# A change to a kernel

A Trainium2 kernel in Tile for eight cores. Each change is traced through the code before it is run; then its result is given, and at the end why.

## The inputs

From the reference program:

~~~python
D_MODEL = 1024
BATCH = 1
SEQ = 256
DEPTH = 2
CTX_LEN = 256
GRID_W = 64
EPS = 1e-6
CONV_W = D_MODEL // 4
CONV_K = 31
MLSTM_DH = 64
MLSTM_W = D_MODEL // 4
MLSTM_HEADS = MLSTM_W // MLSTM_DH
MLSTM_CHUNK = 64
DIFF_DH = 64
DIFF_DV = 2 * DIFF_DH
DIFF_W = D_MODEL // 2
DIFF_HEADS = DIFF_W // DIFF_DV
MIX_W = CONV_W + MLSTM_W + DIFF_W
Q_BLOCK = 128
ROPE_BASE = 10000.0
AXIS_ROT = DIFF_DH // 2
IN_SIZES = (2 * CONV_W, MLSTM_W, MLSTM_W, MLSTM_W, MLSTM_W, 4 * MLSTM_HEADS, 2 * DIFF_HEADS * DIFF_DH, 2 * DIFF_HEADS * DIFF_DH, DIFF_W)
IN_W = sum(IN_SIZES)
PEER_HEADS = 8
PEER_DK = 128
N_KEYS = 128
N_EXPERTS = N_KEYS * N_KEYS
PEER_TOPK = 16
TOKEN_BLOCK = 128
kernel_name = "hybrid_conv_mlstm_diffattn_peer_block"
_drawn_inputs = setup_float32
def setup_float32(seed: int = 0) -> dict:
    key = jax.random.key(0)
    ks = jax.random.split(key, 24)
    f32 = jnp.float32
    def nrm(k, shape, scale):
        return jax.random.normal(k, shape, f32) * scale
    gate_offset = jnp.array([0.0, 3.0, 0.0, 3.0], f32)[None, :, None]
    return {
        "x": nrm(ks[0], (BATCH, SEQ, D_MODEL), 1.0),
        "c": nrm(ks[1], (BATCH, D_MODEL), 1.0),
        "ctx": nrm(ks[2], (BATCH, CTX_LEN, D_MODEL), 1.0),
        "c_ctx": nrm(ks[3], (D_MODEL,), 1.0),
        "ada_w": nrm(ks[4], (DEPTH, D_MODEL, 6 * D_MODEL), 0.5 * D_MODEL ** -0.5),
        "ada_b": nrm(ks[5], (DEPTH, 6 * D_MODEL), 0.02),
        "norm1_g": 1.0 + nrm(ks[6], (DEPTH, D_MODEL), 0.02),
        "norm2_g": 1.0 + nrm(ks[7], (DEPTH, D_MODEL), 0.02),
        "w_in": nrm(ks[8], (DEPTH, D_MODEL, IN_W), D_MODEL ** -0.5),
        "conv_w": nrm(ks[9], (DEPTH, CONV_K, 1, CONV_W), CONV_K ** -0.5),
        "conv_b": nrm(ks[10], (DEPTH, CONV_W), 0.02),
        "conv_ln_g": 1.0 + nrm(ks[11], (DEPTH, CONV_W), 0.02),
        "conv_ln_b": nrm(ks[12], (DEPTH, CONV_W), 0.02),
        "mlstm_gate_b": gate_offset + nrm(ks[13], (DEPTH, 4, MLSTM_HEADS), 0.5),
        "mlstm_norm_g": 1.0 + nrm(ks[14], (DEPTH, MLSTM_DH), 0.02),
        "diff_lambda": nrm(ks[15], (DEPTH, 4, DIFF_DH), 0.1),
        "diff_norm_g": 1.0 + nrm(ks[16], (DEPTH, DIFF_DV), 0.02),
        "w_out": nrm(ks[17], (DEPTH, MIX_W, D_MODEL), MIX_W ** -0.5),
        "peer_wq": nrm(ks[18], (DEPTH, D_MODEL, PEER_HEADS * PEER_DK), D_MODEL ** -0.5),
        "peer_keys": nrm(ks[19], (DEPTH, PEER_HEADS, 2, N_KEYS, PEER_DK // 2), (PEER_DK // 2) ** -0.5),
        "peer_u": nrm(ks[20], (DEPTH, N_EXPERTS, D_MODEL), D_MODEL ** -0.5),
        "peer_v": nrm(ks[21], (DEPTH, N_EXPERTS, D_MODEL), PEER_HEADS ** -0.5),
        "final_g": 1.0 + nrm(ks[22], (D_MODEL,), 0.02),
    }
def setup_float32(seed=0):
    import zlib
    import numpy as np
    out = dict(_drawn_inputs(seed))
    spreads = {}
    factors = {'norm1_g': 5.138,
     'norm2_g': 4.378,
     'conv_b': 7.519,
     'conv_ln_g': 8.0,
     'conv_ln_b': 8.0,
     'mlstm_norm_g': 8.0,
     'diff_lambda': 8.0,
     'diff_norm_g': 7.298,
     'final_g': 2.828}
    for name, (base, spread) in spreads.items():
        noise = np.random.default_rng([zlib.crc32(name.encode()), seed]).standard_normal(out[name].shape)
        drawn = base * np.exp(spread * noise) if base else spread * noise
        out[name] = jnp.asarray(drawn.astype(out[name].dtype))
    for name, factor in factors.items():
        out[name] = (out[name] * factor).astype(out[name].dtype)
    return out
def setup_inputs():
    return {k: jnp.asarray(v).astype(jnp.bfloat16) for k, v in setup_float32(0).items()}
~~~

## The kernel

This version passes the check below. Parts that the changes do not touch are left out, as marked.

~~~python
import math
import numpy as np
import ml_dtypes
from concourse import mybir
import concourse.bass as bass
from concourse.kernels.custom_comms.mesh import (
    tile_mesh_allgather_device,
    tile_mesh_alltoall_device,
)
A = mybir.AluOpType
AF = mybir.ActivationFunctionType
AX = mybir.AxisListType
f32 = mybir.dt.float32
bf = mybir.dt.bfloat16
f16 = mybir.dt.float16
i32 = mybir.dt.int32
# ... lines 17 to 31 left out
def host_consts():
    c = {}
    fl = np.zeros((8, 128, 40), np.float32)
    em = np.zeros((8, 128, 128), np.float32)
    mk = np.zeros((8, 128, 2, 256), np.float32)
    p = np.arange(128)
    for r in range(8):
# ... lines 39 to 48 left out
        em[r] = (p[:, None] % 32 == p[None, :] % 32) * (p[None, :] // 32 == r % 4)
        for j in range(2):
            src = 128 * j + p[:, None]
# ... lines 52 to 83 left out
def bc(ap, shape):
    return ap.to_broadcast(shape)
# ... lines 86 to 88 left out
def _kernel(tc, ins, outs):
    nc = tc.nc
    V, S, T, G = nc.vector, nc.scalar, nc.tensor, nc.gpsimd
    hc = host_consts()
    con = {k: nc.inline_tensor(v, name="cst_" + k) for k, v in hc.items()}
    ld = nc.sync.dma_start
    with tc.sbuf_pool(name="cp", bufs=1) as C, tc.sbuf_pool(name="wp", bufs=1) as W, \
            tc.sbuf_pool(name="fp", bufs=12) as F, tc.sbuf_pool(name="mp", bufs=4) as M, \
            tc.psum_pool(name="pp", bufs=8) as PS:
        def ps(dt=f32, w=512):
            return PS.tile([128, w], dt, name="ps", tag="ps", bufs=6)
        def pu(dt=f32, w=512):
            return PS.tile([128, w], dt, name="pu", tag="pu", bufs=2)
        def fr(dt=f32, w=512):
            return F.tile([128, w], dt, name="fr", tag="fr")
        def sm(w, dt=f32):
            nb = w * (4 if dt in (f32, i32) else 2)
            return M.tile([128, w], dt, name="sm%d" % nb, tag="sm%d" % nb)
        def wt(shape, dt, name, tag, bufs=None):
            return W.tile(shape, dt, name=name, tag=tag, **({"bufs": bufs} if bufs else {}))
        opened = []
        def begin(dsts):
            cm = tc.collective(replica_groups=RG, shared_outs=dsts, sems=len(dsts))
            opened.append((cm, cm.__enter__(), dsts))
# ... lines 113 to 124 left out
        def mod_begin(l):
            modT[l] = C.tile([128, 48, 2], f32, name="modT%d" % l)
            begin([modT[l][:].rearrange("p (r c) v -> p r (c v)", r=8)])
# ... lines 128 to 143 left out
        ld(out=xin[0:32, :], in_=ins["ctx"][0, :, :])
        ld(out=xin[32:64, :], in_=ins["x"][0, :, :])
# ... lines 146 to 151 left out
        eps = C.tile([128, 1], f32, name="eps")
# ... lines 153 to 155 left out
        onesb = C.tile([128, 128], bf, name="onesb")
# ... lines 157 to 159 left out
        RO = {}
# ... lines 161 to 167 left out
        G.dma_start(out=abr[:], in_=ins["ada_b"][:, :].rearrange("l (k p) -> (l k) p", p=128))
# ... lines 169 to 174 left out
        G.dma_start(out=rows[64:66, 0:32], in_=ins["conv_b"][:, :])
        RO["cb"] = 64
        G.dma_start(out=rows[96:98, 0:64], in_=ins["mlstm_norm_g"][:, :])
# ... lines 178 to 181 left out
        def load_win(l):
            w = wt([128, 8, NWC], bf, "win", "win")
            wi = ins["w_in"]
            def part(c0, start, n, reps=1, step=0):
                if reps == 1:
                    src = wi[l, :, bass.ds(start, n) if not isinstance(start, int) else slice(start, start + n)]
                    ld(out=w[:, :, c0:c0 + n], in_=src.rearrange("(k p) c -> p k c", p=128))
                else:
                    src = wi[l, :, bass.ds(start, reps * step)].rearrange("(k p) (z c) -> p k z c", p=128, z=reps)
# ... lines 191 to 203 left out
        win_rest = load_win(0)
        wifs = [None, None]
        def make_wif(l):
            tg = fr()
            tv = tg[:, 0:256].rearrange("p (k q c) -> p k q c", q=2, c=16)
            for q in range(2):
                V.tensor_tensor(tv[:, :, q], wins[l][:, :, 544:560],
                                bc(fl[:, 6 + 16 * q:22 + 16 * q].unsqueeze(1), [128, 8, 16]), A.mult)
            ws = sm(16)
            V.tensor_reduce(ws[:].rearrange("p (k q) -> p k q", q=2), tv, AX.X, A.add)
            wif = wt([128, 8, 128], bf, "wif", "wif")
            G.tensor_copy(wif[:].rearrange("p k (q c) -> p k q c", q=2),
                          bc(ws[:].rearrange("p (k q) -> p k q", q=2).unsqueeze(3), [128, 8, 2, 64]))
            wifs[l] = wif
        pkt = C.tile([128, 1054], f32, name="pkt")
        fl = pkt[:, 0:40]
# ... lines 220 to 222 left out
        em = pkt[:, 734:798].bitcast(bf)
        mkt = pkt[:, 798:1054].bitcast(bf).rearrange("p (j t) -> p j t", j=2)
        def after(ap):
            return lambda dst: G.tensor_copy(dst, ap)
# ... lines 227 to 231 left out
        wo = [None, None]
# ... lines 233 to 262 left out
        UT = [None, None]
# ... lines 264 to 266 left out
        def u_load(l, upto):
            while uld[l] < min(upto, 16):
                i = uld[l]
                st = M.tile([128, 1024], bf, name="ust", tag="ust", bufs=3)
                ld(out=st[:], in_=ins["peer_u"][l, 128 * i:128 * i + 128, :])
                ust[l, i] = st[:]
                uld[l] += 1
        def u_load4(l, tag, gate=None):
            i = uld[l]
            st = wt([128, 4, 1024], bf, "ustx", tag)
# ... lines 277 to 285 left out
        def u_fill(l, n, engs="VS"):
            for _ in range(n):
                i = unext[l]
                if i >= 16:
                    return
                if UT[l] is None:
                    UT[l] = wt([128, 8, 2048], bf, "UT", "UT")
                u_load(l, i + 1)
                unext[l] += 1
                ahead = uld[l] - unext[l]
                pt = pu(bf, 1024)
                for k in range(8):
                    T.transpose(pt[:, 128 * k:128 * k + 128], ust[l, i][:, 128 * k:128 * k + 128], ident[:])
                dst = UT[l][:, :, 128 * i:128 * i + 128]
                src = pt[:].rearrange("p (k j) -> p k j", k=8)
                if engs[i % len(engs)] == "V":
                    V.tensor_copy(dst, src)
                else:
                    S.activation(dst, src, AF.Copy)
                if ahead < 3:
                    u_load(l, i + 4)
        cp_ = pu(bf, 1024)
        T.transpose(cp_[:, 0:16], crow[:], ident[0:16, 0:16])
        cT = C.tile([128, 16], f32, name="cT")
        V.tensor_copy(cT[:], cp_[:, 0:16])
        abT = C.tile([128, 12], f32, name="abT")
        sg = C.tile([128, 16], f32, name="sg")
        S.activation(sg[:], cT[:], AF.Exp, scale=-1.0)
# ... lines 314 to 316 left out
        s4 = C.tile([128, 4, 8], f16, name="s4")
# ... lines 318 to 320 left out
        xT = C.tile([128, 2, 8, 32], f32, name="xT")
        xp = pu(bf, 1024)
        for k in range(8):
            T.transpose(xp[:, 64 * k:64 * k + 64], xin[:, 128 * k:128 * k + 128], ident[0:64, 0:64])
        V.tensor_copy(xT[:].rearrange("p h k u -> p k h u"), xp[:, 0:512].rearrange("p (k h u) -> p k h u", k=8, h=2))
        ion = C.tile([128, 128], i32, name="ion")
# ... lines 327 to 334 stand in the diff
        G.memset(bd[64:128, 64:128], 1.0)
        UB = C.tile([128, 2, 284], f16, name="UB")
        G.memset(UB[:], 0.0)
        w1 = C.tile([64, 512], f32, name="w1")
        G.memset(w1[32:64, :], 1.0)
        w2 = C.tile([64, 512], f32, name="w2")
        G.memset(w2[0:32, :], 1.0 / 32)
        vS = C.tile([128, 4, 65], f16, name="vS")
        G.memset(vS[:], 1.0)
        id16 = C.tile([128, 128], f16, name="id16")
        G.tensor_copy(id16[:], ident[:])
        vec = C.tile([128, 98], f32, name="vec")
        def vcol(key, l, n):
            return vec[:, RO[key] + l * n:RO[key] + (l + 1) * n]
        def rsq(out, in_, scale, n):
            t = sm(n)
            S.activation(t[:], in_, AF.Ln, scale=scale, bias=eps[:])
            S.activation(out, t[:], AF.Exp, scale=-0.5)
        def pstat(xv, nh, eng="S"):
            NT = 32 * nh
            sq = fr(bf, 1024)
# ... lines 356 to 364 left out
            rs = sm(64)
# ... lines 366 to 371 left out
        def mod_mm(l):
            pm = pu()
            for ct in range(6):
                for k in range(8):
                    T.matmul(pm[:, 4 * ct:4 * ct + 4], lhsT=ada[l, k // 4][:, k % 4, 128 * ct:128 * ct + 128],
                             rhs=s4[:, :, k], start=(k == 0), stop=(k == 7))
            mod = modc[l]
            pv = pm[:, 0:24].rearrange("p (c v) -> p c v", v=4)
            V.tensor_tensor(mod[:], pv[:, :, 0:2], bc(abT[:, 6 * l:6 * l + 6].unsqueeze(2), [128, 6, 2]), A.add)
            V.tensor_tensor(mod[:], pv[:, :, 2:4], mod[:], A.add)
            gather([mod[:].rearrange("p c v -> p (c v)")])
# ... lines 383 to 386 left out
        def make_A(l, which=(0, 1)):
            for q, (nm, lst, m) in enumerate((("n1", A1, 1), ("n2", A2, 4))):
                if q not in which:
                    continue
                t = C.tile([128, 2, 8], f32, name="A_%s%d" % (nm, l))
                V.scalar_tensor_tensor(t[:], mchunk(l, m), 1.0, bc(vcol(nm, l, 8).unsqueeze(1), [128, 2, 8]),
# ... lines 393 to 399 left out
        ap_ = pu(bf, 1024)
        T.transpose(ap_[:, 0:12], abr[:], ident[0:12, 0:12])
        V.tensor_copy(abT[:], ap_[:, 0:12])
        mod_mm(0)
# ... lines 404 to 418 stand in the diff
        begin([hTt[0, hf][:, :, a].rearrange("p r k u -> p r (k u)") for a in range(2) for hf in range(2)])
        V.tensor_copy(rows[64:66, 32:128].rearrange("p (g c) -> p g c", g=3), bc(rows[64:66, 0:32].unsqueeze(1), [2, 3, 32]))
        V.tensor_copy(rows[96:98, 64:128], rows[96:98, 0:64])
        vp = pu(bf, 1024)
        T.transpose(vp[:, 0:98], rows[:], ident[0:98, 0:98])
        V.tensor_copy(vec[:], vp[:, 0:98])
        CW = [None, None]
        cbm = C.tile([128, 2], f32, name="cbm")
        def make_conv(l):
            pc = pu()
            cw4 = sm(128, bf)
            G.tensor_copy(cw4[0:32, :].rearrange("p (g c) -> p g c", g=4), bc(cwr[:, l, :].unsqueeze(1), [32, 4, 32]))
            T.matmul(pc[:, 0:32], lhsT=cw4[0:32, :], rhs=ident[0:32, 0:32], start=True, stop=True)
            wsel = sm(8)
            for g in range(4):
                V.tensor_copy(wsel[32 * g:32 * g + 32, :],
                              pc[32 * g:32 * g + 32, 0:32].rearrange("p (j g) -> p j g", g=4)[:, :, g])
            CW[l] = wt([128, 8, 128], bf, "CW", "CW%d" % l)
            for j in range(8):
                G.tensor_scalar(CW[l][:, j, :], em, wsel[:, j:j + 1], None, A.mult)
        gsel = C.tile([128, 4, 16], f32, name="gsel")
# ... lines 440 to 452 stand in the diff
            lsum = sm(4)
            V.tensor_reduce(lsum[:], lpr[:].rearrange("p (a d) -> p a d", a=4), AX.X, A.add)
            lex = sm(4)
            S.activation(lex[:], lsum[:], AF.Exp)
            for l in range(2):
                li = 0.8 - 0.6 * math.exp(-0.3 * l)
                V.tensor_tensor(nlam[:, l:l + 1], lex[:, 2 * l + 1:2 * l + 2], lex[:, 2 * l:2 * l + 1], A.subtract)
                V.tensor_scalar(nlam[:, l:l + 1], nlam[:, l:l + 1], -li, None, A.add)
# ... lines 461 to 474 stand in the diff
                V.tensor_tensor(xnv[:, h], xnv[:, h], bc(shc[:, h0 + h].unsqueeze(2), [128, 8, 32]), A.add)
                S.activation(hi[:, h], xnv[:, h], AF.Copy)
            for h in range(nh):
                V.tensor_tensor(lo[:, h], xnv[:, h], hi[:, h], A.subtract)
        def modnorm(xv, nh, h0, Am, shc, hi, lo):
            xa = fr()
            xav = xa[:, 0:256 * nh].rearrange("p (h k u) -> p h k u", k=8, u=32)
            sq = fr(bf, 1024)
            sqv = sq[:, 0:256 * nh].rearrange("p (h k u) -> p h k u", k=8, u=32)
            S.activation(sqv, xv, AF.Square)
            for h in range(nh):
                V.tensor_tensor(xav[:, h], xv[:, h], bc(Am[:, h0 + h].unsqueeze(2), [128, 8, 32]), A.mult)
            pss = pu()
            NT = 32 * nh
            for k in range(8):
                T.matmul(pss[:, 0:NT].rearrange("p (h u) -> p h u", h=nh), lhsT=onesb[:], rhs=sqv[:, :, k, :],
                         start=(k == 0), stop=(k == 7))
            rs = sm(64)
            rsq(rs[:, 0:NT], pss[:, 0:NT], 1.0 / 1024, NT)
            rv = rs[:, 0:NT].rearrange("p (h u) -> p h u", h=nh)
            for h in range(nh):
                V.tensor_tensor(xav[:, h], xav[:, h], bc(rv[:, h].unsqueeze(1), [128, 8, 32]), A.mult)
                V.tensor_tensor(xav[:, h], xav[:, h], bc(shc[:, h0 + h].unsqueeze(2), [128, 8, 32]), A.add)
                S.activation(hi[:, h], xav[:, h], AF.Copy)
# ... lines 499 to 514 stand in the diff
            h0 = 2 - nh
            xv = xT[:, h0:2]
            NC_ = 256 * nh
            c0 = 512 - NC_
# ... lines 519 to 521 left out
            hv = wt([128, 2, 8, 8, 32], f16, "hv", HV_TAG[l])
            for hf in range(2):
                G.tensor_copy(hv[:, hf], hT[hf][:, :, 0].rearrange("p r k u -> p k r u"))
            gate = after(hT[1][0:1, 7, 1, 7, 31:32])
# ... lines 526 to 530 left out
                u_load4(0, "X5")
                load_keys(0)
            else:
# ... lines 534 to 541 stand in the diff
                        for hf in range(half0, 2):
                            o = out[:, 256 * (hf - half0):256 * (hf - half0) + 256]
                            T.matmul(o.rearrange("p (r u) -> p r u", r=8), lhsT=lhs(k),
# ... lines 545 to 551 left out
            pIF = ps()
            pQK = ps()
            pM = ps()
            proj(pIF[:], wI, [0], True, False)
            proj(pQK[:], wD, [0], True, False)
# ... lines 557 to 562 stand in the diff
            S.activation(ab, ab, AF.Exp, scale=-1.0)
            S.activation(ab, ab, AF.Ln, bias=one1[0:64, :])
# ... lines 565 to 568 left out
            S.activation(qk[:], pQK[:], AF.Copy)
            qT = fr()[0:64, :]
            kT = fr()[0:64, :]
            if l == 0:
                S.activation(qT[:, 0:256], pQK[0:64, 0:256], AF.Copy)
            S.activation(kT[:, 0:256], pQK[64:128, 0:256], AF.Copy)
            pSw = pu()
# ... lines 576 to 580 left out
            V.tensor_tensor_scan(Bf, bc(one1[0:64, :], [64, 512]), lf, 0.0, A.mult, A.add)
# ... lines 582 to 586 left out
            qis = list(range(2 * h0, 4))
            nk_ = lambda qi: 256 if qi < 2 else 512
            mqT = fr()[0:64, :]
            mkT = fr()[0:64, :]
            S.activation(mqT, pM[0:64, :], AF.Copy)
            S.activation(mkT, pM[64:128, :], AF.Copy, scale=0.125)
            for qi in qis:
                if qi == 1:
                    pS[1] = pS[0][:, 256:512]
                else:
                    pS[qi] = ps()[:]
                T.matmul(pS[qi][:, 0:nk_(qi)], lhsT=qT[:, 128 * qi:128 * qi + 128], rhs=kT[:, 0:nk_(qi)],
                         start=True, stop=True)
            Bb = fr()[0:64, :]
            V.tensor_tensor_scan(Bb[:, 255::-1], bc(one1[0:64, :], [64, 256]), lf[:, 255::-1], 0.0, A.mult, A.add)
            V.tensor_tensor_scan(Bb[:, 511:255:-1], bc(one1[0:64, :], [64, 256]), lf[:, 511:255:-1], Bb[:, 0:1], A.mult, A.add)
            Bn = fr()[0:64, :]
            V.scalar_tensor_tensor(Bn, Bb, fl[0:64, 1:2], Bf, A.mult, A.add)
            c_ = fr()[0:64, :]
            V.scalar_tensor_tensor(c_, pIF[0:64, :], ifb[0:64, 2 * l:2 * l + 1], Bn, A.add, A.subtract)
            S.activation(w1[0:32, :], c_[0:32, :], AF.Copy)
            mx, pr = {}, {}
            def smax(qi):
                mx[qi] = sm(4)
                V.tensor_reduce(mx[qi][:, 0:1], pS[qi][:, 0:nk_(qi)], AX.X, A.max)
                V.tensor_scalar(mx[qi][:, 1:2], mx[qi][:, 0:1], -0.125, None, A.mult)
            def sexp(qi):
                pr[qi] = fr(f16, 1024)
                S.activation(pr[qi][:, 0:nk_(qi)], pS[qi][:, 0:nk_(qi)], AF.Exp, scale=0.125, bias=mx[qi][:, 1:2],
                             accum_out=mx[qi][:, 2:3])
            nf = fr()[0:64, :]
            V.tensor_tensor_scan(nf, c_, bc(zer1[0:64, :], [64, 512]), 0.0, A.max, A.max)
            S.mul(nf, nf, fl[0:64, 4:5])
            nb = fr()[0:64, :]
            V.tensor_tensor_scan(nb[:, 255::-1], c_[:, 255::-1], bc(zer1[0:64, :], [64, 256]), 0.0, A.max, A.max)
            V.tensor_tensor_scan(nb[:, 511:255:-1], c_[:, 511:255:-1], bc(zer1[0:64, :], [64, 256]), nb[:, 0:1], A.max, A.max)
            V.scalar_tensor_tensor(w2[32:64, :], nb[32:64, :], fl[32:64, 5:6], nf[32:64, :], A.mult, A.add)
            for qi in qis:
                smax(qi)
            dvS = wt([128, 4, 128], f16, "dvS", "dvS")
            pV = [ps(), ps()]
            for i in range(4):
                half, r0 = i // 2, 4 * (i % 2)
                dst = pV[i // 2][:, 192 * (i % 2):192 * (i % 2) + 192]
                for k in range(8):
                    T.matmul(dst, lhsT=hv[:, half, k, r0:r0 + 4, :].rearrange("p r u -> p (r u)"),
                             rhs=w[:, k, 256:448], start=(k == 0), stop=(k == 7))
            for q in range(2):
                pv = pV[q][:, 0:384].rearrange("p (i c) -> p i c", i=2)
                S.activation(vS[:, 2 * q:2 * q + 2, 0:64], pv[:, :, 0:64], AF.Copy)
# ... lines 637 to 642 stand in the diff
            S.activation(sgm[0:32, 0:NC_], pA[32:64, 0:NC_], AF.Exp, scale=-1.0)
            S.activation(sgm[0:32, 0:NC_], sgm[0:32, 0:NC_], AF.Ln, bias=one1[0:32, :])
            S.activation(sgm[0:32, 0:NC_], sgm[0:32, 0:NC_], AF.Exp, scale=-1.0)
            def norm_p():
                for qi in qis:
                    V.reciprocal(mx[qi][:, 3:4], mx[qi][:, 2:3])
                    V.tensor_scalar(pr[qi][:, 0:nk_(qi)], pr[qi][:, 0:nk_(qi)], mx[qi][:, 3:4], None, A.mult)
# ... lines 650 to 656 stand in the diff
                return ap.rearrange("p (h s u) -> p h s u", s=8, u=32)
            dw, mP = [], []
            for j in range(4):
                t0 = 256 * max(h0, j // 2)
                n = 512 - t0
                pD = ps()
# ... lines 663 to 667 left out
                S.activation(dj[:, 0:n], pD[:, 0:n], AF.Exp)
                pSm = ps()
                T.matmul(pSm[:, 0:n], lhsT=mkT[:, 128 * j:128 * j + 128], rhs=mqT[:, t0:512], start=True, stop=True)
# ... lines 671 to 686 stand in the diff
                pt = pu(f16, 1024)
                for kt in range(nk // 128):
                    T.transpose(pt[:, 128 * kt:128 * kt + 128], pr[qi][:, 128 * kt:128 * kt + 128], id16[:])
                src = pt[:, 0:nk].rearrange("p (k q) -> p k q", q=128)
                dst = PT[:, 0:nk // 128, 128 * qi:128 * qi + 128]
                if qi % 2 == 0:
                    V.tensor_copy(dst, src)
                else:
                    S.activation(dst, src, AF.Copy)
# ... lines 696 to 720 stand in the diff
                T.matmul(pm4[:, i:i + 1], lhsT=mt[32:33, 128 * i:128 * i + 128], rhs=one1[32:33, :],
                         start=True, stop=True)
            for i in range(2 * h0, 4):
# ... lines 724 to 727 left out
            nI = 4 - 2 * h0
            pNv = pN[:, 65 * 2 * h0:260].rearrange("p (i c) -> p i c", c=65)
            den = sm(4)
            emt = sm(4)
            S.activation(emt[:, 0:nI], pm4[:, 2 * h0:4], AF.Exp, scale=-1.0)
            S.activation(den[:, 0:nI], pNv[:, :, 64], AF.Abs)
            V.tensor_tensor(den[:, 0:nI], den[:, 0:nI], emt[:, 0:nI], A.max)
            V.reciprocal(den[:, 0:nI], den[:, 0:nI])
            h2m = fr(f16, 1024)
# ... lines 737 to 752 stand in the diff
                for rr in range(4):
                    T.matmul(p1v[:, q], lhsT=id16[:], rhs=rcv[:, 4 * q + rr, 0:3, :], start=(rr == 0), stop=(rr == 3))
            hsm, yc, og = p1v[:, :, 0, :], p1v[:, :, 1, :], p1v[:, :, 2, :]
            od = fr()
            odv = od[:, 0:4 * NT].rearrange("p (h t) -> p h t", h=4)
            rv = rcv[:].rearrange("p (h s) a t -> p h s a t", s=2)
            V.scalar_tensor_tensor(odv, rv[:, :, 1, 3, :], nlam[:, l:l + 1], rv[:, :, 0, 3, :], A.mult, A.add)
            sq = fr(bf, 1024)
            sq2 = fr()
            V.tensor_tensor(sq[:, 2 * NT:6 * NT], od[:, 0:4 * NT], od[:, 0:4 * NT], A.mult)
            S.activation(sq2[:, 0:2 * NT].rearrange("p (q t) -> p q t", q=2), yc, AF.Square)
# ... lines 764 to 817 stand in the diff
                V.tensor_tensor(tv, pd, bc(mchunk(l, m)[:, h, n0:n1].unsqueeze(2), [128, n1 - n0, 32]), A.mult)
                V.tensor_tensor(xT[:, h, n0:n1], xT[:, h, n0:n1], tv, A.add)
            pyv = py[:, 0:8 * NT].rearrange("p (k h u) -> p k h u", k=8, h=nh)
            for h in range(nh):
                resid(pyv[:, :, h, :], 2, h0 + h)
            _tap("xm%d" % l, xT[:])
            h2 = wt([128, 2, nh, 8, 32], f16, "h2", "hs")
            modnorm(xv, nh, h0, A2[l], mchunk(l, 3), h2[:, 0], h2[:, 1])
            gather([h2[:, 0].rearrange("p h k u -> p (h k u)")])
            grs = []
            def gr_begin():
                gr = wt([128, 8, 16, 32], f16, "GRt", "GR", 2)
                grs.append(gr)
                begin([gr[:].rearrange("p r i u -> p r (i u)")])
# ... lines 832 to 838 stand in the diff
                for a in range(2):
                    for k in range(8):
# ... lines 841 to 843 left out
            qh = fr(f16, 1024)
            S.activation(qh[:, 0:8 * NT], pq[:, 0:8 * NT], AF.Copy)
            V.tensor_tensor(qh[:, 512:512 + 8 * NT], pq[:, 0:8 * NT], qh[:, 0:8 * NT], A.subtract)
            gate = after(h2T[0:1, 7, 0, 7, 31:32])
# ... lines 848 to 852 left out
            else:
                load_v(1, 2, gate)
                load_v(1, 3)
            NG = 128 // NT
            HG = 8 // NG
            nb_ = HG // 2
            psc = [ps() for _ in range(nb_)]
            for b in range(nb_):
                for a in range(2):
# ... lines 862 to 870 stand in the diff
                for _ in range(n):
                    i = uh[0]
                    uh[0] += 1
                    while unext[l] < min(i + 2, 16):
                        u_fill(l, 1, "VS")
                    pH = ps()
                    for k in range(8):
                        T.matmul(pH[:, 0:NC_].rearrange("p (h r u) -> p h r u", r=8, u=32),
                                 lhsT=UT[l][:, k, 128 * i:128 * i + 128],
                                 rhs=h2T[:, :, :, k, :].rearrange("p r h u -> p h r u"),
                                 start=(k == 0), stop=(k == 7))
                    S.activation(act[:, i, :], pH[:, 0:NC_], AF.Gelu)
            st = sm(HG * 32)
            stv = st[:].rearrange("p (h a k) -> p h a k", a=2, k=16)
            for b in range(nb_):
                en = fr()
                V.scalar_tensor_tensor(en[:].bitcast(i32).rearrange("p (r n) -> p r n", n=128),
                                       psc[b][:].bitcast(i32).rearrange("p (r n) -> p r n", n=128), -128, bc(ion[:].unsqueeze(1), [128, 4, 128]),
                                       A.bitwise_and, A.bitwise_or)
                for r in range(4):
                    o = st[:, 16 * (4 * b + r):16 * (4 * b + r) + 16]
                    row = en[:, 128 * r:128 * r + 128]
                    V.max(o[:, 0:8], row)
                    V.match_replace(row, o[:, 0:8], row, -3e38)
                    V.max(o[:, 8:16], row)
            iti = sm(HG * 32, i32)
            V.tensor_scalar(iti[:], st[:].bitcast(i32), 127, None, A.bitwise_and)
            HK = HG * 16
            H(2 if l == 0 else 3)
            itx = [fr(f16, 1024) for _ in range(2)]
            itv = iti[:].rearrange("p (h a k) -> p h a k", a=2, k=16)
            for a in range(2):
                S.activation(itx[a][:, 0:16 * HK].rearrange("p (j h k) -> p j h k", h=HG, k=16),
                             bc(itv[:, :, a, :].rearrange("p h j -> p j h").unsqueeze(3), [128, 16, HG, 16]), AF.Copy)
            cand = fr()
            cv = cand[:, 0:HG * NCAND].rearrange("p (h c) -> p h c", c=NCAND)
            c0_ = 0
            for a0, na, nbb in CAND:
                o = cv[:, :, c0_:c0_ + na * nbb].rearrange("p h (a b) -> p h a b", b=nbb)
                V.tensor_tensor(o, bc(stv[:, :, 0, a0:a0 + na].unsqueeze(3), [128, HG, na, nbb]),
                                bc(stv[:, :, 1, 0:nbb].unsqueeze(2), [128, HG, na, nbb]), A.add)
                c0_ += na * nbb
            V.scalar_tensor_tensor(cv.bitcast(i32), cv.bitcast(i32), -256,
                                   bc(code.unsqueeze(1), [128, HG, NCAND]), A.bitwise_and, A.bitwise_or)
            best = sm(HK)
            for h in range(HG):
# ... lines 917 to 921 left out
            X3 = M.tile([128, 3, HK], f16, name="X3", tag="X3", bufs=1)
            gx = sm(HK)
            gxv = gx[:].rearrange("p (h k) -> p h k", k=16)
            V.tensor_tensor(gxv, bv, bc(bv[:, :, 0:1], [128, HG, 16]), A.subtract)
            abi = sm(HG * 32, i32)
            V.tensor_scalar(abi[:, 0:HK], best[:].bitcast(i32), 4, 15, A.logical_shift_right, A.bitwise_and)
            V.tensor_scalar(abi[:, HK:2 * HK], best[:].bitcast(i32), 15, None, A.bitwise_and)
            abf = sm(HG * 32, f16)
            V.tensor_copy(abf[:], abi[:])
            H(4 if l == 0 else 3)
            S.preload_act_table_set("natural_log_exp_and_others")
# ... lines 933 to 941 stand in the diff
                    o = X3[:, a, :] if nn == HK else eq[:, 0:nn]
                    V.tensor_tensor(o, eq[:, 0:nn], eq[:, nn:2 * nn], A.add)
                    nn //= 2
            gs = sm(4)
            V.tensor_reduce(gs[:, 0:HG], gxv, AX.X, A.add)
            V.reciprocal(gs[:, 0:HG], gs[:, 0:HG])
            V.tensor_tensor(X3[:, 2, :].rearrange("p (h k) -> p h k", k=16), gxv,
                            bc(gs[:, 0:HG].unsqueeze(2), [128, HG, 16]), A.mult)
            H(2)
            _tap("X3%d" % l, X3[:])
            pid3 = pu()
            for q in range(3):
                for g in range(NG):
                    T.matmul(pid3[HK * g:HK * g + HK, NT * q:NT * q + NT], lhsT=X3[:, q, :],
                             rhs=id16[:, NT * g:NT * g + NT], start=True, stop=True)
            K3 = M.tile([128, 3, NT], f16, name="K3", tag="K3", bufs=1)
            V.tensor_copy(K3[:], pid3[:, 0:3 * NT].rearrange("p (q t) -> p q t", q=3))
            GR = grs
            for hf in range(nh):
                GS = wt([128, 128, 32], f16, "GSt", "GS", 2)
# ... lines 962 to 999 left out
            def out_piece(hf, q0, q1):
                nd = 2 * (q1 - q0)
                PO = wt([128, 8, nd, 32], f16, "PO", "GS", 2)
                for q in ((2, 3, 0, 1) if q1 - q0 == 4 else range(q0, q1)):
                    for d in range(2):
# ... lines 1005 to 1008 left out
                        dst = PO[:, :, 2 * (q - q0) + d, :]
                        src = pd[:, 0:256].rearrange("p (s u) -> p s u", u=32)
# ... lines 1011 to 1061 left out
        rs = pstat(xT[:, 1:2], 1)
# ... lines 1063 to 1075 left out
~~~

## The check

Each version is built for the chip and then run in the instruction-level simulator with its race detector on. The run must end, and the outputs must be finite and agree with the reference within bounds. A version can fail by a data race, a semaphore race, a deadlock, NaN or inf, wrong values, a read of memory that it has not written, or a refusal by the build. The simulator fills memory that was never written with NaN and refuses most reads of bytes that still belong to an earlier tile. Tile gives a tile its slot at its first write; tiles of one tag take their slots in the order in which the code first writes them, while other ready work may be reordered; a deadlock over slots is found when the kernel is built.

## Change 1, to the kernel above

~~~diff
--- before.py
+++ after.py
@@ -327,8 +327,6 @@
         G.iota(ion[:], pattern=[[1, 128]], base=0, channel_multiplier=0)
         ix = C.tile([128, 128, 8], f16, name="ix")
         G.tensor_copy(ix[:], bc(ion[:].unsqueeze(2), [128, 128, 8]))
-        ia = C.tile([128, 16, 64], f16, name="ia")
-        G.tensor_copy(ia[:], bc(ion[:, 0:16].unsqueeze(2), [128, 16, 64]))
         bd = C.tile([128, 128], bf, name="bd")
         G.memset(bd[:], 0.0)
         G.memset(bd[0:64, 0:64], 1.0)
@@ -404,15 +402,6 @@
         gate = after(modc[0][0:1, 0, 0:1])
         gate(pkt[0:1, 0:1])
         ld(out=pkt[:], in_=con["pk"][bass.ds(pid, 1), :, :].rearrange("o p k -> (o p) k"))
-        win_rest()
-        gb = C.tile([128, 32], bf, name="gb")
-        ld(out=gb[:], in_=ins["mlstm_gate_b"][:, :, :].rearrange("l g h -> (l g h)").partition_broadcast(128))
-        dl = C.tile([128, 512], bf, name="dl")
-        ld(out=dl[:], in_=ins["diff_lambda"][:, :, :].rearrange("l g h -> (l g h)").partition_broadcast(128))
-        cwr = C.tile([32, 2, 32], bf, name="cwr")
-        G.memset(cwr[:], 0.0)
-        ld(out=cwr[0:31, :, :], in_=ins["conv_w"][:, :, 0, :].rearrange("l k c -> k l c"))
-        u_load(0, 3)
         hTt = {}
         for hf in range(2):
             hTt[0, hf] = wt([128, 8, 2, 8, 32], f16, "hT", H_TAG[0][hf])
@@ -440,13 +429,14 @@
         ifb = C.tile([128, 4], f32, name="ifb")
         nlam = C.tile([128, 2], f32, name="nlam")
         gd = C.tile([128, 2], f32, name="gd")
-        def make_small():
-            V.tensor_scalar(cbm[:], vec[:, RO["cb"]:RO["cb"] + 2], fl[:, 2:3], None, A.mult)
+        def make_ifb():
             for l in range(2):
                 for q in range(2):
                     V.tensor_tensor(gsel[:, 2 * l + q, :], gb[:, 16 * l:16 * l + 16],
                                     fl[:, 6 + 16 * q:22 + 16 * q], A.mult)
             V.tensor_reduce(ifb[:], gsel[:], AX.X, A.add)
+        def make_small():
+            V.tensor_scalar(cbm[:], vec[:, RO["cb"]:RO["cb"] + 2], fl[:, 2:3], None, A.mult)
             lpr = sm(256)
             dlv = dl[:].rearrange("p (a b d) -> p a b d", a=4, b=2)
             V.tensor_tensor(lpr[:].rearrange("p (a d) -> p a d", a=4), dlv[:, :, 0, :], dlv[:, :, 1, :], A.mult)
@@ -461,14 +451,11 @@
                 V.tensor_scalar(gd[:, l:l + 1], vcol("dng", l, 1), 1.0 - li, None, A.mult)
         KT = [None, None]
         def make_keys(l):
-            KT[l] = wt([128, 8, 256], bf, "KT", "PT")
-            G.memset(KT[l][:], 0.0)
+            KT[l] = wt([128, 8, 128], bf, "KT", "KT")
             kp = pu(bf, 1024)
             for h in range(8):
                 T.transpose(kp[:, 128 * h:128 * h + 128], keyr[l][:, h, :, :].rearrange("p a d -> p (a d)"), ident[:])
-            kv = kp[:].rearrange("p (h n) -> p h n", h=8)
-            V.tensor_copy(KT[l][0:64, :, 0:128], kv[0:64])
-            S.activation(KT[l][64:128, :, 128:256], kv[64:128], AF.Copy)
+            S.activation(KT[l][:], kp[:].rearrange("p (h n) -> p h n", h=8), AF.Copy)
         def mod_hl(xnv, nh, h0, Am, shc, hi, lo):
             for h in range(nh):
                 V.tensor_tensor(xnv[:, h], xnv[:, h], bc(Am[:, h0 + h].unsqueeze(2), [128, 8, 32]), A.mult)
@@ -499,16 +486,21 @@
             for h in range(nh):
                 V.tensor_tensor(lo[:, h], xav[:, h], hi[:, h], A.subtract)
         hs0 = wt([128, 2, 2, 8, 32], f16, "hs", "hs")
-        make_wif(0)
-        make_conv(0)
-        u_fill(0, 1)
         make_A(0, (0,))
         mod_hl(xnv, 2, 0, A1[0], mchunk(0, 0), hs0[:, 0], hs0[:, 1])
         gather([hs0[:, a, hf].rearrange("p k u -> p (k u)") for a in range(2) for hf in range(2)])
+        win_rest(after(hs0[0:1, 1, 1, 7, 31:32]))
+        gb = C.tile([128, 32], bf, name="gb")
+        ld(out=gb[:], in_=ins["mlstm_gate_b"][:, :, :].rearrange("l g h -> (l g h)").partition_broadcast(128))
+        dl = C.tile([128, 512], bf, name="dl")
+        ld(out=dl[:], in_=ins["diff_lambda"][:, :, :].rearrange("l g h -> (l g h)").partition_broadcast(128))
+        cwr = C.tile([32, 2, 32], bf, name="cwr")
+        G.memset(cwr[:], 0.0)
+        ld(out=cwr[0:31, :, :], in_=ins["conv_w"][:, :, 0, :].rearrange("l k c -> k l c"))
+        u_load(0, 3)
         _tap("hs0", hs0[:])
+        make_wif(0)
         make_A(0, (1,))
-        u_fill(0, 2)
-        make_small()
         def layer(l, u_mix, u_tok):
             nh = 2 - l
             NT = 32 * nh
@@ -534,8 +526,9 @@
                 load_wo(1, gate)
                 u_load4(1, "X4")
                 u_load4(1, "X5")
-            if l == 0:
-                mod_begin(1)
+            snd = wt([128, 8, 4, NT], f16, "snd", "GS", 2)
+            rcv = wt([128, 8, 4, NT], f16, "rcv", "GS", 2)
+            begin([rcv[:].rearrange("p r a t -> p r (a t)")])
             def proj(out, lhs, passes, first, last, half0=0):
                 for a in passes:
                     for k in range(8):
@@ -557,6 +550,8 @@
             proj(pIF[:], wI, [1], False, True)
             proj(pQK[:], wD, [1], False, True)
             proj(pM[:], wM, [0], True, False)
+            if l == 0:
+                make_ifb()
             bf_ = ifb[64:128, 2 * l + 1:2 * l + 2]
             ab = fr()[0:64, :]
             S.activation(ab, pIF[64:128, :], AF.Abs, bias=bf_)
@@ -637,6 +632,10 @@
                 S.activation(dvS[:, 2 * q:2 * q + 2, :], pv[:, :, 64:192], AF.Copy)
             for qi in qis:
                 sexp(qi)
+            if l == 0:
+                make_small()
+                make_conv(0)
+                make_conv(1)
             pA = ps()
             proj(pA[0:96, 0:NC_], wA, [0], True, True, h0)
             sgm = fr()
@@ -650,7 +649,6 @@
             u16 = fr(f16, 1024)
             oS = fr(f16, 1024)
             S.activation(oS[64:96, 0:NC_], pA[64:96, 0:NC_], AF.Copy)
-            snd = wt([128, 8, 4, NT], f16, "snd", "GS", 2)
             def slot(j):
                 return snd[:, :, j, :].rearrange("p s (h u) -> p h s u", u=32)
             def pview(ap):
@@ -671,16 +669,15 @@
                 pj = fr(f16, 1024)
                 V.tensor_tensor(pj[:, t0:512], pSm[:, 0:n], dj[:, 0:n], A.mult)
                 mP.append(pj)
-                if j == 1:
-                    V.tensor_tensor(u16[0:32, 0:NC_], pA[0:32, 0:NC_], sgm[0:32, 0:NC_], A.mult)
-                    norm_p()
-                    for g in range(4):
-                        src = u16[0:32, 0:NC_].rearrange("p (s t) -> p s t", t=256)
-                        dst = UB[32 * g:32 * g + 32, 0:nh, 15 - g:271 - g]
-                        if g % 2 == 0:
-                            G.tensor_copy(dst, src)
-                        else:
-                            V.tensor_copy(dst, src)
+            V.tensor_tensor(u16[0:32, 0:NC_], pA[0:32, 0:NC_], sgm[0:32, 0:NC_], A.mult)
+            norm_p()
+            for g in range(4):
+                src = u16[0:32, 0:NC_].rearrange("p (s t) -> p s t", t=256)
+                dst = UB[32 * g:32 * g + 32, 0:nh, 15 - g:271 - g]
+                if g % 2 == 0:
+                    G.tensor_copy(dst, src)
+                else:
+                    V.tensor_copy(dst, src)
             PT = wt([128, 4, 512], f16, "PT", "PT")
             for qi in qis:
                 nk = nk_(qi)
@@ -696,25 +693,6 @@
             mt = fr()
             V.scalar_tensor_tensor(mt[32:64, :], w2[32:64, :], -32.0, Bn[32:64, :], A.mult, A.add)
             load_wq(l)
-            if l == 0:
-                mod_mm(1)
-            rcv = wt([128, 8, 4, NT], f16, "rcv", "GR", 2)
-            begin([rcv[:].rearrange("p r a t -> p r (a t)")])
-            pC = ps()
-            for j in range(8):
-                T.matmul(pC[:, 0:NC_].rearrange("p (s t) -> p s t", t=256), lhsT=CW[l][:, j, :],
-                         rhs=UB[:, 0:nh, 4 * j:4 * j + 256], start=(j == 0), stop=(j == 7))
-            S.activation(slot(1), pview(pC[:, 0:NC_]), AF.Identity, bias=cbm[:, l:l + 1])
-            pO = ps()
-            for half in range(h0, 2):
-                nkt = 2 if half == 0 else 4
-                for kt in range(nkt):
-                    T.matmul(pO[:, 256 * half:256 * half + 256], lhsT=dvS[:, kt, :],
-                             rhs=PT[:, kt, 256 * half:256 * half + 256], start=(kt == 0), stop=(kt == nkt - 1))
-            V.tensor_copy(slot(3), pview(pO[:, c0:512]))
-            pOg = pu()
-            T.matmul(pOg[:, 0:NC_], lhsT=em[64:96, :], rhs=oS[64:96, 0:NC_], start=True, stop=True)
-            S.activation(slot(2), pview(pOg[:, 0:NC_]), AF.Copy)
             pN = ps()
             pm4 = pu()
             for i in range(2 * h0, 4):
@@ -737,16 +715,34 @@
             h2v = h2m[:, 0:128 * nI].rearrange("p (i g e) -> p i g e", g=2, e=64)
             for g in range(2):
                 V.tensor_tensor(h2v[:, :, g, :], pNv[:, :, 0:64], bc(den[:, 0:nI].unsqueeze(2), [128, nI, 64]), A.mult)
+            pC = ps()
+            for j in range(8):
+                T.matmul(pC[:, 0:NC_].rearrange("p (s t) -> p s t", t=256), lhsT=CW[l][:, j, :],
+                         rhs=UB[:, 0:nh, 4 * j:4 * j + 256], start=(j == 0), stop=(j == 7))
+            S.activation(slot(1), pview(pC[:, 0:NC_]), AF.Identity, bias=cbm[:, l:l + 1])
+            pO = ps()
+            for half in range(h0, 2):
+                nkt = 2 if half == 0 else 4
+                for kt in range(nkt):
+                    T.matmul(pO[:, 256 * half:256 * half + 256], lhsT=dvS[:, kt, :],
+                             rhs=PT[:, kt, 256 * half:256 * half + 256], start=(kt == 0), stop=(kt == nkt - 1))
+            V.tensor_copy(slot(3), pview(pO[:, c0:512]))
+            pOg = pu()
+            T.matmul(pOg[:, 0:NC_], lhsT=em[64:96, :], rhs=oS[64:96, 0:NC_], start=True, stop=True)
+            S.activation(slot(2), pview(pOg[:, 0:NC_]), AF.Copy)
+            make_keys(l)
             ph = pu(f16, 1024)
             for i in range(nI):
                 T.transpose(ph[:, 128 * i:128 * i + 128], h2v[:, i, :, :].rearrange("p g e -> p (g e)"), id16[:])
             S.mul(slot(0), pview(ph[:, 0:NC_]), fl[:, 3:4])
             _tap("snd%d" % l, snd[:])
             a2a(snd[:].rearrange("p s a t -> p s (a t)"))
+            if l == 0:
+                mod_begin(1)
+                mod_mm(1)
             h2T = wt([128, 8, nh, 8, 32], f16, "h2T", H2_TAG[l])
             begin([h2T[:].rearrange("p r h k u -> p r (h k u)")])
             u_fill(l, u_mix)
-            make_keys(l)
             p1 = ps()
             p1v = p1[:, 0:6 * NT].rearrange("p (q a t) -> p q a t", q=2, a=3)
             for q in range(2):
@@ -764,54 +760,57 @@
             S.activation(sq[:, 0:2 * NT].rearrange("p (q t) -> p q t", q=2), hsm, AF.Square)
             V.tensor_copy(sq2[:, 2 * NT:4 * NT].rearrange("p (q t) -> p q t", q=2), yc)
             pst = ps()
+            T.matmul(pst[:, 2 * NT:6 * NT], lhsT=onesb[:], rhs=sq[:, 2 * NT:6 * NT], start=True, stop=True)
             for q in range(2):
                 T.matmul(pst[:, 6 * NT:7 * NT], lhsT=ones[:], rhs=sq2[:, (2 + q) * NT:(3 + q) * NT],
                          start=(q == 0), stop=(q == 1))
             for q in range(2):
                 T.matmul(pst[:, 7 * NT:8 * NT], lhsT=ones[:], rhs=sq2[:, q * NT:(q + 1) * NT],
                          start=(q == 0), stop=(q == 1))
-            T.matmul(pst[:, 2 * NT:6 * NT], lhsT=onesb[:], rhs=sq[:, 2 * NT:6 * NT], start=True, stop=True)
             T.matmul(pst[:, 0:2 * NT], lhsT=bd[:], rhs=sq[:, 0:2 * NT], start=True, stop=True)
+            u_fill(l, 2)
             rs = fr()
             mu = sm(64)
-            S.mul(mu[:, 0:NT], pst[:, 6 * NT:7 * NT], 1.0 / 256)
             mu2 = sm(64)
+            mix = wt([128, 8, NT], f16, "mix", "mix")
+            ez = fr()
+            S.activation(ez[:, 2 * NT:4 * NT].rearrange("p (q t) -> p q t", q=2), og, AF.Exp, scale=-1.0)
+            S.activation(rs[:, 2 * NT:6 * NT], pst[:, 2 * NT:6 * NT], AF.Ln, scale=1.0 / 128, bias=eps[:])
+            S.activation(rs[:, 2 * NT:6 * NT], rs[:, 2 * NT:6 * NT], AF.Exp, scale=-0.5)
+            V.tensor_scalar(mu[:, 0:NT], pst[:, 6 * NT:7 * NT], 1.0 / 256, None, A.mult)
             V.tensor_tensor(mu2[:, 0:NT], mu[:, 0:NT], mu[:, 0:NT], A.mult)
             V.scalar_tensor_tensor(mu2[:, 0:NT], pst[:, 7 * NT:8 * NT], 1.0 / 256, mu2[:, 0:NT], A.mult, A.subtract)
             V.tensor_scalar(mu2[:, 0:NT], mu2[:, 0:NT], 0.0, None, A.max)
             S.activation(rs[:, 6 * NT:7 * NT], mu2[:, 0:NT], AF.Ln, bias=eps[:])
-            S.activation(rs[:, 2 * NT:6 * NT], pst[:, 2 * NT:6 * NT], AF.Ln, scale=1.0 / 128, bias=eps[:])
+            S.activation(rs[:, 6 * NT:7 * NT], rs[:, 6 * NT:7 * NT], AF.Exp, scale=-0.5)
             S.activation(rs[:, 0:2 * NT], pst[:, 0:2 * NT], AF.Ln, scale=1.0 / 64, bias=eps[:])
-            S.activation(rs[:, 0:7 * NT], rs[:, 0:7 * NT], AF.Exp, scale=-0.5)
-            mix = wt([128, 8, NT], f16, "mix", "mix")
+            S.activation(rs[:, 0:2 * NT], rs[:, 0:2 * NT], AF.Exp, scale=-0.5)
             z = fr()
             zv = z[:, 0:2 * NT].rearrange("p (q t) -> p q t", q=2)
             ycs = sq2[:, 2 * NT:4 * NT].rearrange("p (q t) -> p q t", q=2)
             V.tensor_tensor(zv, ycs, bc(mu[:, 0:NT].unsqueeze(1), [128, 2, NT]), A.subtract)
+            V.scalar_tensor_tensor(mix[:, 4:8, :].rearrange("p h t -> p (h t)"), od[:, 0:4 * NT], gd[:, l:l + 1],
+                                   rs[:, 2 * NT:6 * NT], A.mult, A.mult)
             V.tensor_tensor(zv, zv, bc(rs[:, 6 * NT:7 * NT].unsqueeze(1), [128, 2, NT]), A.mult)
             for q in range(2):
                 V.tensor_scalar(zv[:, q, :], zv[:, q, :], vcol("clg", l, 2)[:, q:q + 1], vcol("clb", l, 2)[:, q:q + 1],
                                 A.mult, A.add)
-            ez = fr()
-            S.activation(ez[:, 2 * NT:4 * NT].rearrange("p (q t) -> p q t", q=2), og, AF.Exp, scale=-1.0)
             S.activation(ez[:, 0:2 * NT], z[:, 0:2 * NT], AF.Exp, scale=-1.0)
-            V.scalar_tensor_tensor(mix[:, 4:8, :].rearrange("p h t -> p (h t)"), od[:, 0:4 * NT], gd[:, l:l + 1],
-                                   rs[:, 2 * NT:6 * NT], A.mult, A.mult)
             S.activation(ez[:, 0:4 * NT], ez[:, 0:4 * NT], AF.Ln, bias=one1[:])
             S.activation(ez[:, 0:4 * NT], ez[:, 0:4 * NT], AF.Exp, scale=-1.0)
-            V.tensor_tensor(mix[:, 0:2, :], zv, ez[:, 0:2 * NT].rearrange("p (q t) -> p q t", q=2), A.mult)
             hr = fr()
             hrv = hr[:, 0:2 * NT].rearrange("p (q t) -> p q t", q=2)
             V.tensor_tensor(hrv, hsm, rs[:, 0:2 * NT].rearrange("p (q t) -> p q t", q=2), A.mult)
             V.scalar_tensor_tensor(mix[:, 2:4, :].rearrange("p q t -> p (q t)"), hr[:, 0:2 * NT], vcol("mng", l, 1),
                                    ez[:, 2 * NT:4 * NT], A.mult, A.mult)
+            V.tensor_tensor(mix[:, 0:2, :], zv, ez[:, 0:2 * NT].rearrange("p (q t) -> p q t", q=2), A.mult)
             _tap("mix%d" % l, mix[:])
-            u_fill(l, 2)
             py = ps()
-            for d in range(8):
-                for k in range(8):
-                    T.matmul(py[:, NT * d:NT * d + NT], lhsT=wo[l][:, k, 128 * d:128 * d + 128], rhs=mix[:, k, :],
-                             start=(k == 0), stop=(k == 7))
+            for ks in ((4, 5, 6, 7), (2, 3), (0, 1)):
+                for d in range(8):
+                    for k in ks:
+                        T.matmul(py[:, NT * d:NT * d + NT], lhsT=wo[l][:, k, 128 * d:128 * d + 128], rhs=mix[:, k, :],
+                                 start=(k == 4 and d == 0), stop=(k == 1 and d == 7))
             def resid(pd, m, h, n0=0, n1=8, np_=8):
                 tmp = fr()
                 tv = tmp[:, 0:32 * (n1 - n0)].rearrange("p (k u) -> p k u", u=32)
@@ -832,7 +831,6 @@
             gr_begin()
             if l == 0:
                 make_A(1)
-                make_conv(1)
             u_fill(l, u_tok)
             pq = ps()
             for h in range(8):
@@ -862,9 +860,13 @@
                     for hh in range(2 * b, 2 * b + 2):
                         for g in range(NG):
                             h = HG * g + hh
-                            T.matmul(psc[b][NT * g:NT * g + NT, 256 * (hh % 2):256 * (hh % 2) + 256],
-                                     lhsT=qh[:, 512 * a + NT * h:512 * a + NT * h + NT], rhs=KT[l][:, h, :],
-                                     start=(a == 0 and hh % 2 == 0), stop=(a == 1 and hh % 2 == 1))
+                            for z in range(2):
+                                c_o = 256 * (hh % 2) + 128 * z
+                                T.matmul(psc[b][NT * g:NT * g + NT, c_o:c_o + 128],
+                                         lhsT=qh[64 * z:64 * z + 64, 512 * a + NT * h:512 * a + NT * h + NT],
+                                         rhs=KT[l][64 * z:64 * z + 64, h, :],
+                                         start=(a == 0 and hh % 2 == 0 and z == 0),
+                                         stop=(a == 1 and hh % 2 == 1 and z == 1))
             act = wt([128, 16, NC_], f16, "act", "B2")
             uh = [0]
             def H(n):
@@ -933,9 +935,9 @@
             S.activation(gx[:], gx[:], AF.Exp)
             for a in range(2):
                 eq = fr(f16, 1024)
-                e3 = eq[:, 0:16 * HK].rearrange("p (j m) -> p j m", m=HK)
-                V.tensor_tensor(e3, bc(abf[:, HK * a:HK * a + HK].unsqueeze(1), [128, 16, HK]), ia[:, :, 0:HK],
-                                A.is_equal)
+                e3 = eq[:, 0:16 * HK].rearrange("p (j m z) -> p j m z", j=16, z=8)
+                V.tensor_tensor(e3, bc(abf[:, HK * a:HK * a + HK].rearrange("p (m z) -> p m z", z=8).unsqueeze(1), [128, 16, HK // 8, 8]),
+                                bc(ix[:, 0:16, :].unsqueeze(2), [128, 16, HK // 8, 8]), A.is_equal)
                 V.tensor_tensor(eq[:, 0:16 * HK], eq[:, 0:16 * HK], itx[a][:, 0:16 * HK], A.mult)
                 nn = 8 * HK
                 while nn >= HK:
~~~

### Trace

1. Hunks in order.
 - `ia` removed from `C`, 16*64*2 = 2048 B per partition.
 - `win_rest()`, `gb`, `dl`, `cwr` and `u_load(0, 3)` move behind the gather of `hs0`; `win_rest` now takes a gate.
 - `make_ifb` split out of `make_small`.
 - `KT` shrinks to [128, 8, 128] and moves from tag "PT" to tag "KT".
 - `make_wif(0)` moves; `make_conv(0)`, `make_small()` and three early fills leave the prologue.
 - `snd` and `rcv` both use tag "GS", with `begin` of `rcv` early; `mod_begin(1)` and `mod_mm(1)` move behind `a2a`.
 - The `j == 1` block moves behind its loop; the `pN` block moves before `pC`; `make_keys(l)` moves before `ph`.
 - The mix statistics are reordered; `py` gets one start over three k groups.
 - The `psc` matmuls split into z halves with K = 64. `e3` reads `ix`.

2. Space. `ia` gives back 2048 B and `KT` needs 8*128*2 = 2048 B. Tag "PT" still holds `PT`, 4*512*2 = 4096 B, the old `KT` size. The net change in the visible tiles is zero.

3. Is anything read before it is written after the prologue move? `make_wif(0)` reads `wins[0]` and `fl`; it now follows `win_rest(after(hs0[0:1, 1, 1, 7, 31:32]))`. That element is written by the last `V.tensor_tensor(lo[:, h], ...)` of `mod_hl`, with h = 1. The body of `win_rest` is left out. `make_ifb` reads `gb`, loaded earlier, and stands before `bf_ = ifb[...]`. `make_small` writes `cbm` before `slot(1)` and `nlam` before its use behind `a2a`. `CW[0]` and `CW[1]` are written before `pC`. Every moved name has its writer ahead of the first printed read.

4. Can the new place of `make_small` starve tag "sm16" (4 slots)? At l = 0, `mx[0]` to `mx[3]` occupy all four, and `lsum = sm(4)` needs a fifth. `mx[0]` is freed by `norm_p`, which comes later in the code. `V.reciprocal(mx[qi][:, 3:4], mx[qi][:, 2:3])` and the scaling of `pr` depend only on `sexp` and allocate nothing, so they can be scheduled while `lsum` waits. There is no edge from `lsum` to `norm_p`, hence no cycle.

5. Does moving the `j == 1` block overfill "fr" (12 slots)? Live at j = 2: `Bn`, `mqT`, `mkT`, four `pr`, `sgm`, `oS`, `mP[0:2]`, and a `dj` if that hidden line uses `fr`: 12, and `pj` is a thirteenth. A `pr` is freed by `norm_p` and the transposes into `PT`, which need only "pu" slots and `PT`, not a new `fr`. That work is ready and can go ahead; `u16` takes its slot only at its later write. No cycle results from the printed lines.

6. Collectives. At l = 0 the new sequence is begin `rcv`, `a2a`, `mod_begin(1)`, gather in `mod_mm(1)`, begin `h2T`. Each call meets the one open entry. For "GS", `snd` and `rcv` take the two slots, 4096 B each against 8192 B for `GSt`; `GSt` is written only after the readers of `rcv`. This closes on program dependencies.

7. `py`. The first matmul is d = 0, k = 4, with start, M = 128: by the Trainium skill's PSUM page this clears the written bits of the whole bank in all four quadrants. Then d = 1, k = 4 finds clear bits and overwrites; d = 7, k = 7 adds; d = 0, k = 2 adds. The last, d = 7, k = 1, adds. At l = 0 the columns reach 8*64 = 512, one bank. Right sums.

8. `pst`. Each accumulation group finishes before the next start; columns 2NT:6NT, 6NT:7NT, 7NT:8NT and 0:2NT are disjoint. A later start clears bits but not data. The divided Ln/Exp calls cover 0:2NT, 2NT:6NT and 6NT:7NT, which together are the old 0:7NT.

9. `e3`. HK is 64 at l = 0 and 32 at l = 1, so m is 8 or 4. `ix[:, 0:16, :].unsqueeze(2)` gives j over [16, m, 8]; `abf` gives entry 8m+z. The same comparison as with `ia`. Three free dims appear also in the `cand` operands, so the shape is acceptable.

10. Fills. The early three fills had `u_load` at 6 before `u_load4`; now it stands at 3. The first `u_fill` finds i = 0 loaded. Three fewer fills meet indices three lower, so the buffer's release keeps its distance. `H` tops up with `while unext[l] < min(i + 2, 16)`.

11. `make_keys` values. The transpose leaves `KT[l]` partition 64a+d holding key half a. z = 0 contracts rows 0–63 of `qh` and `KT` into columns c_o to c_o+127, z = 1 contracts rows 64–127 into the next 128. Bits: start at a = 0, hh even, z = 0 for each g clears that g's quadrants; z = 1 then overwrites, hh odd overwrites, a = 1 adds. The arithmetic is the old zero-padded result.

12. But how are the two z halves ordered on the array? Take l = 0, b = 0, a = 0, hh = 0, g = 0. z = 0: `lhsT=qh[0:64, 0:64]`, K = 64, start partition 0, output `psc[0][0:64, 0:128]`. z = 1: `lhsT=qh[64:128, 0:64]`, start partition 64, output `psc[0][0:64, 128:256]`. The row tile follows the operand's start partition, so these are row tiles 0 and 64. Both write the same bank, quadrants 0 and 1. Next g = 1 repeats this at partitions 64–127, columns 256 wide; the last pair (hh = 1, g = 1) does it again. At l = 1, NT = 32, the pair lies in one quadrant.

13. Does queue order protect the pair? The TensorE page of the Trainium skill says matmuls in different row groups run concurrently, starting about 4 ns apart. Its PSUM page says different row tiles may not access one bank at the same time, and that such writes into one bank and quadrant raise a collision at four or more columns; here there are 128. Disjoint columns do not help. Tile puts only queue order between two TensorE instructions, and no wait stands between z = 0 and z = 1; both go into one tile `psc[b]`. The old `rhs=KT[l][:, h, :]` with zeros used all 128 rows, so it had only column tiles. The suspicion is not closed by any line.

14. Do other row tiles share a bank? `pOg` uses rows 64–95 alone in its tile, `pm4` row 32 alone. Only `psc` mixes them.

15. Weighing. Spaces, slots, moved writers and sums hold on the printed lines. The one open fault is the pair of row tiles 0 and 64 writing one bank of `psc[b]` with nothing between them, on every trip of both layers. The forecast is a PSUM bank conflict reported as a race; the remaining doubt is whether the detector treats same-engine writes this way.

Verdict before the run: it fails with a data race (chance of passing: 40 in 100).

### Result

The version deadlocked.

~~~text
concourse.bass_interp.DeadlockException: Deadlock detected!
Tile sm16_582 (needed by I-583, InstTensorReduce from kernel.py::444) is waiting for a slot of tag 'sm16' (without tag= or offset=, a tile's tag is its name) of pool 'mp' (bufs=4); all of that tag's slots are held by sm16_520, sm16_523, sm16_526, sm16_529.
Tile wq_724 (needed by I-725, InstDMACopy from kernel.py::246) is waiting for a slot of tag 'X1' of pool 'wp' (bufs=1); all of that tag's slots are held by hT_281.
If the tiles on a line above must be live at the same time, raise bufs= for their tag or give some of them another tag.
Core 0, ins I-585, InstActivation from kernel.py::446 deadlocked waiting for instruction I-583, InstTensorReduce from kernel.py::444 to complete in instruction I-585
Core 0, ins I-586, InstTensorTensor from kernel.py::449 deadlocked waiting for instruction I-585, InstActivation from kernel.py::446 to complete in instruction I-586
Core 0, ins I-586, InstTensorTensor from kernel.py::449 deadlocked waiting for instruction I-583, InstTensorReduce from kernel.py::444 to start in instruction I-586
Core 0, ins I-587, InstTensorScalarPtr from kernel.py::450 deadlocked waiting for instruction I-586, InstTensorTensor from kernel.py::449 to complete in instruction I-587
Core 0, ins I-588, InstTensorScalarPtr from kernel.py::451 deadlocked waiting for instruction I-587, InstTensorScalarPtr from kernel.py::450 to start in instruction I-588
Core 0, ins I-589, InstTensorTensor from kernel.py::449 deadlocked waiting for instruction I-585, InstActivation from kernel.py::446 to complete in instruction I-589
Core 0, ins I-589, InstTensorTensor from kernel.py::449 deadlocked waiting for instruction I-588, InstTensorScalarPtr from kernel.py::451 to start in instruction I-589
Core 0, ins I-590, InstTensorScalarPtr from kernel.py::450 deadlocked waiting for instruction I-589, InstTensorTensor from kernel.py::449 to complete in instruction I-590
[cut]
~~~

## Why change 1 failed

Another version passed the same check. Against the failing version (the hunks that bear on the fault; one other is left out):

~~~diff
--- before.py
+++ after.py
@@ -601,8 +601,9 @@
             V.scalar_tensor_tensor(c_, pIF[0:64, :], ifb[0:64, 2 * l:2 * l + 1], Bn, A.add, A.subtract)
             S.activation(w1[0:32, :], c_[0:32, :], AF.Copy)
             mx, pr = {}, {}
+            mxt = M.tile([128, 16], f32, name="mxt", tag="mxt", bufs=1)
             def smax(qi):
-                mx[qi] = sm(4)
+                mx[qi] = mxt[:, 4 * qi:4 * qi + 4]
                 V.tensor_reduce(mx[qi][:, 0:1], pS[qi][:, 0:nk_(qi)], AX.X, A.max)
                 V.tensor_scalar(mx[qi][:, 1:2], mx[qi][:, 0:1], -0.125, None, A.mult)
             def sexp(qi):
@@ -853,20 +854,16 @@
                 load_v(1, 3)
             NG = 128 // NT
             HG = 8 // NG
-            nb_ = HG // 2
-            psc = [ps() for _ in range(nb_)]
-            for b in range(nb_):
-                for a in range(2):
-                    for hh in range(2 * b, 2 * b + 2):
-                        for g in range(NG):
-                            h = HG * g + hh
-                            for z in range(2):
-                                c_o = 256 * (hh % 2) + 128 * z
-                                T.matmul(psc[b][NT * g:NT * g + NT, c_o:c_o + 128],
-                                         lhsT=qh[64 * z:64 * z + 64, 512 * a + NT * h:512 * a + NT * h + NT],
-                                         rhs=KT[l][64 * z:64 * z + 64, h, :],
-                                         start=(a == 0 and hh % 2 == 0 and z == 0),
-                                         stop=(a == 1 and hh % 2 == 1 and z == 1))
+            psc = [ps() for _ in range(2)]
+            for a in range(2):
+                for hh in range(HG):
+                    for g in range(NG):
+                        h = HG * g + hh
+                        for z in range(2):
+                            T.matmul(psc[z][NT * g:NT * g + NT, 128 * hh:128 * hh + 128],
+                                     lhsT=qh[64 * z:64 * z + 64, 512 * a + NT * h:512 * a + NT * h + NT],
+                                     rhs=KT[l][64 * z:64 * z + 64, h, :],
+                                     start=(a == 0 and hh == 0), stop=(a == 1 and hh == HG - 1))
             act = wt([128, 16, NC_], f16, "act", "B2")
             uh = [0]
             def H(n):
~~~

The message says that `sm16_582` waits for a slot and that all four "sm16" slots are held. `sm(4)` in f32 is 16 bytes, tag "sm16", and pool `M` has `bufs=4`. At l = 0 `qis` is 0 to 3, so `smax` takes four such tiles as `mx[0]` to `mx[3]`. The holders' numbers 520, 523, 526 and 529 step by three, which is one tile and the two Vector instructions of each `smax` call, so these are the four named holders.

The change puts `make_small()` directly after the `sexp` loop. Its `lsum = sm(4)` is a fifth tile, first written by the `V.tensor_reduce` I-583. The slots come free only after `norm_p`, whose `V.reciprocal` and `V.tensor_scalar` stand later on the same engine.

The rule for this kernel, which runs under `tc.manual_schedule()`, comes from the message: a Vector instruction waits for the Vector instruction before it to start. I-588 waits for I-587 "to start", and I-589 for I-588, though the `gd` line and the `nlam` lines exchange no data. So `norm_p` waits behind I-583, and I-583 waits for a slot that `norm_p` must release. The wait of `wq_724` for `hT_281` is likely a consequence.

The kernel before the change calls `make_small()` in the prologue, before any `mx` tile exists. The repair cures the fault: `mxt`, with its own tag, holds all four slices, and `lsum` and `lex` find "sm16" free.

On a chip. The build stops while the instructions are being ordered, so no program exists and nothing reaches a chip.

The trace in hindsight. Step 4 reached the exact place and counted it rightly, four `mx` tiles and `lsum` the fifth, then closed it with "they can be scheduled while `lsum` waits". It assumed that later Vector work with no data edge may pass a Vector instruction that lacks a slot. "There is no edge from `lsum` to `norm_p`" overlooked the order of the engine itself. Both are `V.` calls, and `make_small()` stands before `norm_p()` in the code: that should have kept the suspicion open. Step 15 then counted "slots" among the things that hold, and forecast a data race where the run deadlocked.

Step 5 rests on the same leap, letting `norm_p` and the transposes run ahead to free `pr`. The Vector engine stopped at I-583, before that loop, so the message neither shows nor clears a shortage of "fr"; the reasoning fails, and its conclusion is not tested by this run.

Steps 12 to 14 named a second fault, row tiles 0 and 64 writing one bank of `psc[b]`. The skill pages support the hazard, but the build stopped before it, so it is not run. The passing version does not have it: `psc[z]` gives each row tile its own PSUM tile.

To carry over. When a helper that allocates from a rotating tag moves to a place where all slots of that tag are live, check whether the releasing instructions stand later on the same engine as the new tile's first write. If they do, and the engine issues in written order, as under `tc.manual_schedule()`, the absence of a data edge does not let them go first.
